# A change to a kernel

A Trainium2 kernel in raw Bass. Each change is traced through the code before it is run; then its result is given, and at the end why.

## The inputs

From the reference program:

~~~python
D_MODEL = 1024
BATCH = 1
SEQ = 512
DEPTH = 1
DEC_BATCH = 8
DEC_SEQ = 4
PAST_LEN = 2048
PAGE_SIZE = 128
LRU_WIDTH = D_MODEL // 2
LRU_BLOCKS = 8
LRU_BLOCK_W = LRU_WIDTH // LRU_BLOCKS
CONV_W = 4
RG_C = 8.0
ATTN_WIDTH = D_MODEL - LRU_WIDTH
HEAD_DIM = 64
N_HEADS = ATTN_WIDTH // HEAD_DIM
IDX_HEADS = 8
IDX_DIM = 64
TOPK_MAX = 256
QBLOCK = 128
D_FF = 4 * D_MODEL
ROPE_THETA = 10000.0
EPS = 1e-6
PROJ_SIZES = (LRU_WIDTH, LRU_WIDTH, ATTN_WIDTH, ATTN_WIDTH, ATTN_WIDTH, IDX_HEADS * IDX_DIM, IDX_DIM, IDX_HEADS)
D_IN_PROJ = sum(PROJ_SIZES)
kernel_name = 'hymba_rglru_dsa_step'
_drawn_inputs = setup_inputs
def setup_inputs(seed: int = 0) -> dict:
    key = jax.random.key(seed)
    ks = jax.random.split(key, 24)
    n_pages = PAST_LEN // PAGE_SIZE
    n_pool = (DEC_BATCH * n_pages * 5) // 4
    nrm = lambda k, shape, s: jax.random.normal(k, shape, jnp.float32) * s
    page_table = jax.random.permutation(ks[0], n_pool)[:DEC_BATCH * n_pages].reshape(DEC_BATCH, n_pages).astype(jnp.int32)
    u = jax.random.uniform(ks[1], (DEPTH, LRU_WIDTH), jnp.float32, 0.9, 0.999)
    a0 = u ** (1.0 / RG_C)
    lam = jnp.log(a0 / (1.0 - a0))
    return {
        'x_prompt': nrm(ks[2], (BATCH, SEQ, D_MODEL), 1.0),
        'x_sample': nrm(ks[3], (DEC_BATCH, DEC_SEQ, D_MODEL), 1.0),
        'cache_k': nrm(ks[4], (DEPTH, n_pool, PAGE_SIZE, N_HEADS, HEAD_DIM), 1.0),
        'cache_v': nrm(ks[5], (DEPTH, n_pool, PAGE_SIZE, N_HEADS, HEAD_DIM), 1.0),
        'cache_kidx': nrm(ks[6], (DEPTH, n_pool, PAGE_SIZE, IDX_DIM), 1.0),
        'state_h': nrm(ks[7], (DEPTH, DEC_BATCH, LRU_WIDTH), 0.5),
        'state_conv': nrm(ks[8], (DEPTH, DEC_BATCH, CONV_W - 1, LRU_WIDTH), 1.0),
        'page_table': page_table,
        'g_pre_mix': 1.0 + nrm(ks[9], (DEPTH, D_MODEL), 0.02),
        'w_in': nrm(ks[10], (DEPTH, D_MODEL, D_IN_PROJ), D_MODEL ** -0.5),
        'conv_w': nrm(ks[11], (DEPTH, CONV_W, LRU_WIDTH), CONV_W ** -0.5),
        'conv_b': nrm(ks[12], (DEPTH, LRU_WIDTH), 0.01),
        'w_a': nrm(ks[13], (DEPTH, LRU_BLOCKS, LRU_BLOCK_W, LRU_BLOCK_W), LRU_BLOCK_W ** -0.5),
        'b_a': nrm(ks[14], (DEPTH, LRU_WIDTH), 0.01),
        'w_i': nrm(ks[15], (DEPTH, LRU_BLOCKS, LRU_BLOCK_W, LRU_BLOCK_W), LRU_BLOCK_W ** -0.5),
        'b_i': nrm(ks[16], (DEPTH, LRU_WIDTH), 0.01),
        'lam': lam,
        'w_out': nrm(ks[17], (DEPTH, D_MODEL, D_MODEL), D_MODEL ** -0.5),
        'g_post_mix': 1.0 + nrm(ks[18], (DEPTH, D_MODEL), 0.02),
        'g_pre_ffn': 1.0 + nrm(ks[19], (DEPTH, D_MODEL), 0.02),
        'w_ff1': nrm(ks[20], (DEPTH, D_MODEL, D_FF), D_MODEL ** -0.5),
        'w_ff2': nrm(ks[21], (DEPTH, D_FF, D_MODEL), D_FF ** -0.5),
        'g_post_ffn': 1.0 + nrm(ks[22], (DEPTH, D_MODEL), 0.02),
    }
def setup_inputs(seed=0):
    import zlib
    import numpy as np
    out = dict(_drawn_inputs(seed))
    spreads = {}
    factors = {'b_a': 22.439, 'b_i': 8.0, 'g_post_mix': 10.704, 'g_pre_ffn': 39.181, 'g_post_ffn': 58.803}
    for name, (base, spread) in spreads.items():
        noise = np.random.default_rng([zlib.crc32(name.encode()), seed]).standard_normal(out[name].shape)
        drawn = base * np.exp(spread * noise) if base else spread * noise
        out[name] = __import__('jax').numpy.asarray(drawn.astype(out[name].dtype))
    for name, factor in factors.items():
        out[name] = (out[name] * factor).astype(out[name].dtype)
    return out
~~~

## The kernel

This version passes the check below. Parts that the changes do not touch are left out, as marked.

~~~python
from contextlib import ExitStack
import concourse.bass as bass
from concourse import mybir
P = 128
F32 = mybir.dt.float32
F32R = mybir.dt.float32r
I32 = mybir.dt.int32
ALU = mybir.AluOpType
ACT = mybir.ActivationFunctionType
AX_X = mybir.AxisListType.X
D_MODEL = 1024
SEQ = 512
DEC_BATCH = 8
DEC_SEQ = 4
NS = DEC_BATCH * DEC_SEQ
NT = SEQ + NS
HALF = NT // 2
PAST = 2048
# ... lines 19 to 21 left out
WIDTH = 512
CT = WIDTH // P
NH = 8
HD = 64
KT = D_MODEL // P
D_FF = 4 * D_MODEL
FT = D_FF // P
QB = SEQ // P
TOPK_P = min(256, SEQ // 4)
TOPK_S = min(256, (PAST + DEC_SEQ) // 4)
# ... lines 32 to 39 stand in the diff
TILE_SLOT = (0, 1, 0, 0, 0, 0, 1)
OUT_OF_REACH = -2.0 ** 100
TAKEN = -3e38
XW = 3 + SEQ + DEC_BATCH * (3 + DEC_SEQ)
SCALE = HD ** -0.5
IDX_SCALE = (HD ** -0.5) * (NH ** -0.5)
G_PRE_MIX, G_POST_MIX, G_PRE_FFN, G_POST_FFN = 0, 8, 16, 24
CONV_W0, CONV_B, B_A, B_I, LAM, H0, CONV0 = 32, 48, 52, 56, 60, 64, 96
# ... lines 48 to 56 stand in the diff
SLOTS = 4
V_ORDER = (4, 0, 1, 2, 3)
MID_VALUES = 19
NH_ORDER = (4, 5, 6, 7, 0, 1, 2, 3)
OUT_ORDER = ((0, 1, 2, 3, 4, 5, 6, 7), (0, 4, 5, 6, 7, 1, 2, 3))
# ... lines 62 to 69 stand in the diff
        def sem(name):
            return ctx.enter_context(nc.semaphore(name))
        bank = [ctx.enter_context(nc.psum_tensor(f"bank{i}", [P, 512], F32)) for i in range(8)]
# ... lines 73 to 76 left out
        def over(name, shape, place, offset, dt=F32R):
            return nc.alloc_sbuf_tensor_at(name, shape, dt, offset=start[place] + 4 * offset)
        regX = region("regX", [P, KT * NT])
        regR = region("regR", [P, KT * NT])
        regM = region("regM", [P, KT * NT])
        regQ = region("regQ", [P, KT * NT])
        wring = region("wring", [P, 2, 4096])
        arena = region("arena", [P, 17872])
        scp = region("scp", [P, 1152])
        qbd = region("qbd", [P, DEC_BATCH, CT, 32])
# ... lines 87 to 94 stand in the diff
        w_lo = [over(f"w_lo{s}", [P, PIECE], *raw_at[s]) for s in range(4)]
        w_hi = [over(f"w_hi{s}", [P, PIECE], *hi_at[s]) for s in range(4)]
# ... lines 97 to 113 left out
        kwrow = sb("kwrow", [P, 5, 72])
        wgate = sb("wgate", [P, 2, CT, P])
# ... lines 116 to 121 stand in the diff
        wm = sb("wm", [P, GRP, NS])
        newmask = sb("newmask", [P, NS])
        par = sb("par", [P, NPAR])
# ... lines 125 to 138 left out
        eps = sb("eps", [P, 1])
        root_eps = sb("root_eps", [P, 1])
        steps = sb("steps", [1, KSTEPS * 4], I32)
        stat = sb("stat", [P, 4, 4])
        sstat = sb("sstat", [P, GRP, 8])
        def tiles(region, n=KT):
            return region[:, 0:n * NT].rearrange("p (k t) -> p k t", t=NT)
        xT = tiles(regX)
        hnT = tiles(regR)
        mixT = tiles(regM)
        sqT = tiles(regQ)
# ... lines 150 to 156 stand in the diff
        spare = regM[:, 0:4 * NT]
        lists = spare[0:NS, 0:CHUNKS * TOPK_S].rearrange("q (c i) -> q c i", c=CHUNKS)
        merged = [spare[0:NS, (4 + 2 * i) * TOPK_S:(6 + 2 * i) * TOPK_S] for i in range(2)]
        above, upto = spare[:, 0:ROW], spare[:, ROW:2 * ROW]
        at = 0
# ... lines 162 to 174 left out
        kT = carve(CT * NT).rearrange("p (k t) -> p k t", t=NT)
# ... lines 176 to 178 left out
        kiT = carve(NT)
# ... lines 180 to 190 left out
        sinT = lx[:, 5 * NT:6 * NT]
        xcs = [lx[:, i * NT:(i + 1) * NT] for i in range(2)]
# ... lines 193 to 199 stand in the diff
        w_tile = [[wring[:, s, m * PIECE:(m + 1) * PIECE].rearrange("p (k c) -> p k c", k=KT) for m in range(CT)] for s in range(2)]
        w_value = wring[:, 1, :].rearrange("p (k c) -> p k c", k=KT)
        const_in = sem("const_in")
# ... lines 203 to 207 left out
        w_value_in = sem("w_value_in")
        kidx_in = [sem(f"kidx_in{g}") for g in range(GRP)]
# ... lines 210 to 216 stand in the diff
        gemm_ev = sem("gemm_ev")
        sq_even = sem("sq_even")
# ... lines 219 to 222 left out
        sq_rd = sem("sq_rd")
# ... lines 224 to 228 left out
        y_rd = sem("y_rd")
# ... lines 230 to 299 left out
        hn_lo_rd = sem("hn_lo_rd")
        piece_in = [sem(f"piece_in{s}") for s in range(4)]
        mix_hi_rd = sem("mix_hi_rd")
        mix_lo_rd = sem("mix_lo_rd")
        wo_hi_rd = sem("wo_hi_rd")
# ... lines 305 to 321 stand in the diff
            for m in tiles:
                eng.dma_start(wring[:, slot, m * PIECE:(m + 1) * PIECE], src[m]).then_inc(w_in[slot][m], 16)
        @block.sync
        def _(eng):
            for i in range(4):
                c = slice(i * 2 * NT, (i + 1) * 2 * NT)
                eng.dma_start(regX[:, c], xT_d[:, c]).then_inc(x_in[i], 16)
            load_tiles(eng, QI, range(CT))
            eng.dma_start(steps[:, :], steps_d).then_inc(steps_in, 16)
            eng.dma_start(pages[:, :, :], bass.AP(tensor=pages_d.tensor, offset=0, ap=[[4 * NPG // 2, 2], [0, HD], [1, 4 * NPG // 2]])).then_inc(const_in, 16)
            eng.dma_start(keyoff[:, :], keyoff_d).then_inc(const_in, 16)
            eng.dma_start(wkw, w_kw_d).then_inc(kw_in, 16)
# ... lines 334 to 339 stand in the diff
            load_tiles(eng, Q, range(CT))
            page_regs = [eng.alloc_register(f"page{b4}") for b4 in range(4)]
            def stream(s, slot, landed, table, freed, uses):
# ... lines 343 to 346 left out
                for b4 in range(4):
                    eng.dma_start(slot[:, b4, :], table[bass.ds(page[b4], 1), :, :].rearrange("a p c -> p (a c)")).then_inc(landed, 16)
# ... lines 349 to 373 left out
            values(3, 3, st_tr, 5)
# ... lines 375 to 404 stand in the diff
            steps = [0]
            def link(ins):
                steps[0] += 1
                ins.then_inc(pool_step, 1)
                eng.wait_ge(pool_step, steps[0])
            def gather(dst, rows, index, landed):
                eng.indirect_dma_start(dst, None, rows, bass.IndirectOffsetOnAxis(ap=index, axis=0)).then_inc(landed, 16)
# ... lines 412 to 414 left out
            nc.gpsimd.memset(scs[0:P - NS, CHUNK:ROW], OUT_OF_REACH).then_inc(pad_rd, 1)
# ... lines 416 to 444 left out
            for c in range(CT):
                eng.wait_ge(xc_rd, c + 1)
                nc.gpsimd.tensor_copy(pack[:, c, 0:3], xl[:, c, SEQ:SEQ + 3])
                nc.gpsimd.tensor_copy(pack[:, c, 3:27].rearrange("p (b t) -> p b t", t=3),
                                      xl[:, c, 3 + SEQ:XW].rearrange("p (b w) -> p b w", w=3 + DEC_SEQ)[:, :, DEC_SEQ:DEC_SEQ + 3]).then_inc(pk_rd, 1)
            eng.wait_ge(gemm_ev, E_WO)
            for m in range(CT):
                eng.dma_start(wring[:, 0, m * PIECE:(m + 1) * PIECE], w_out_d[m]).then_inc(out_in[m], 16)
            for c in range(CT):
                eng.wait_ge(scan_rd, c + 1)
                nc.gpsimd.tensor_copy(pack[:, c, 27:28], xl[:, c, SEQ - 1:SEQ])
                nc.gpsimd.tensor_copy(pack[:, c, 28:36], xl[:, c, SEQ:NT].rearrange("p (b t) -> p b t", t=DEC_SEQ)[:, :, DEC_SEQ - 1]).then_inc(pk_rd, 1)
            eng.wait_ge(pk_rd, 2 * CT)
            eng.dma_start(lru_d, pack[:, :, :]).then_inc(state_stored, 16)
            eng.wait_ge(v_mm, KSTEPS)
# ... lines 460 to 468 stand in the diff
            def link(ins):
                steps[0] += 1
                ins.then_inc(act_step, 1)
                eng.wait_ge(act_step, steps[0])
# ... lines 473 to 475 left out
            eng.dma_start(par[:, :], par_d).then_inc(par_in, 16)
# ... lines 477 to 481 left out
            def root_mean_square(norm):
                eng.wait_ge(ssq_mm, NORM[norm] + 1)
                eng.wait_ge(averager_rd, 1)
                out = rstd_in if norm == "in" else rstd
                for b, c in zip(NORMS[NORM[norm]][1], half_cols):
                    if b is not None:
                        nc.scalar.activation(out[:, c], bank[b][:, 0:HALF], ACT.Sqrt, bias=eps[:, 0:1]).then_inc(rms_rd, 1)
            root_mean_square("in")
            def rotary_tile(t, e, parts=P, scores=None):
                if t >= 2:
                    eng.wait_ge(rope_out, t - 1)
                for hf in range(2):
                    if scores:
                        sample_scores(scores + 2 * hf)
                    src = gemm_out(e + hf)
                    c = slice(hf * HALF, (hf + 1) * HALF)
                    nc.scalar.copy(raw[0:parts, t % 2, c], src[0:parts, 0:HALF])
                    for q in range(parts // 32):
                        last = nc.scalar.copy(swp[32 * q:32 * q + 32, t % 2, c], src[32 * (q ^ 1):32 * (q ^ 1) + 32, 0:HALF])
                    if parts == HD:
                        last = nc.scalar.copy(kw[HD:HD + NH, c], src[HD:HD + NH, 0:HALF])
# ... lines 503 to 740 left out
            def sample_heads_out():
                for g in range(GRP):
                    eng.wait_ge(so_tr, g + 1)
                    for m in range(CT):
                        for hh in range(2):
                            h = 2 * m + hh
                            src = bank[6 + g][HD * hh:HD * hh + HD, m * P:(m + 1) * P].rearrange("p (b h t) -> p b h t", b=4, h=NH)[:, :, h, :]
                            dst = mixT[HD * hh:HD * hh + HD, 4 + m, SEQ + 16 * g:SEQ + 16 * g + 16].rearrange("p (b t) -> p b t", b=4)
                            last = nc.scalar.copy(dst, src)
                    last.then_inc(so_ev, 1)
            def mixer_out(hf, i):
                src = gemm_out(E_WO + KT * hf + i)
# ... lines 753 to 755 left out
                nc.scalar.activation(sqT[:, m, c], src[:, 0:HALF], ACT.Square).then_inc(gemm_ev, 1)
            def residual_squares(hf, tiles_):
                for k in tiles_:
                    eng.wait_ge(x1_rd, hf * KT + k + 1)
                    nc.scalar.activation(sqT[:, k, half_cols[hf]], xT[:, k, half_cols[hf]], ACT.Square).then_inc(sq_rd, 1)
            def round_input(hf, tiles_):
                for k in tiles_:
                    eng.wait_ge(hn_f, hf * KT + k + 1)
                    nc.scalar.copy(hn_hi[:, k, half_cols[hf]], normed[:, k % 4, half_cols[hf]]).then_inc(hn_hi_rd, 1)
# ... lines 765 to 771 stand in the diff
                if m == 0:
# ... lines 773 to 798 left out
            round_input(0, range(4, KT))
            mixer_out(1, 6)
# ... lines 801 to 845 stand in the diff
            vec = nc.vector
            def link(ins):
                steps[0] += 1
                ins.then_inc(dve_step, 1)
                eng.wait_ge(dve_step, steps[0])
            vec.memset(eps[:, :], EPS)
            vec.memset(averager[:, :], 1.0 / D_MODEL).then_inc(averager_rd, 1)
# ... lines 853 to 859 left out
            def inverse_rms(norm):
                roots = roots_before(norm)
                for b, c in zip(NORMS[NORM[norm]][1], half_cols):
                    if b is not None:
                        roots += 1
                        eng.wait_ge(rms_rd, roots)
                        ins = vec.reciprocal(rstd[:, c], rstd[:, c])
                ins.then_inc(rstd_rd, 1)
                eng.wait_ge(rstd_rd, NORM[norm])
# ... lines 869 to 1145 left out
            def rest_of_piece(n):
                eng.wait_ge(w_hi_rd, n + 1)
                vec.tensor_tensor(w_lo[n % 4][:, :], w_raw[n % 4][:, :], w_hi[n % 4][:, :].bitcast(F32), ALU.subtract).then_inc(w_lo_rd, 1)
            def rest_of_input(hf, k):
                c = half_cols[hf]
                eng.wait_ge(hn_hi_rd, hf * KT + k + 1)
                vec.tensor_tensor(hn_lo[:, k, c], normed[:, k % 4, c], hn_hi[:, k, c].bitcast(F32), ALU.subtract).then_inc(hn_lo_rd, 1)
            def sum_of_squares(hf, landed, counts, first=1, last=KT, order=OUT_ORDER[0]):
                c, total = half_cols[hf], order[0]
                for k in range(first, last):
                    eng.wait_ge(landed, counts + k + 1)
                    ins = vec.tensor_tensor(sqT[:, total, c], sqT[:, total, c], sqT[:, order[k], c], ALU.add)
                    if k < KT - 1:
                        link(ins)
                if last == KT:
                    ins.then_inc(sum_rd, 1)
            def mark(ins):
                steps[0] += 1
                ins.then_inc(dve_step, 1)
                return steps[0]
            def residuals_and_squares(hf):
                c = half_cols[hf]
                total = sqT[:, 0, c]
                for k in range(KT + 3):
                    if k < KT:
                        now = mark(vec.tensor_tensor(oT[:, k, c], oT[:, k, c], rstd[:, c], ALU.mult))
                    if 1 <= k <= KT:
                        eng.wait_ge(dve_step, scaled)
                        vec.tensor_tensor(xT[:, k - 1, c], xT[:, k - 1, c], oT[:, k - 1, c], ALU.add).then_inc(x1_rd, 1)
                    scaled = now
                    if k >= 4:
                        eng.wait_ge(sq_rd, hf * KT + k - 2)
                        if k >= 5:
                            eng.wait_ge(dve_step, summed)
                        ins = vec.tensor_tensor(total, total, sqT[:, k - 3, c], ALU.add)
# ... lines 1181 to 1195 stand in the diff
                vec.tensor_tensor(xT[:, k, c], xT[:, k, c], oT[:, k, c], ALU.add).then_inc(x1_rd, 1)
            def normalized_input(hf, k):
                c = half_cols[hf]
                eng.wait_ge(x1_rd, (hf + 1) * KT)
                if k >= 4:
# ... lines 1201 to 1215 stand in the diff
            rest_of_piece(0)
            inverse_rms("x0")
# ... lines 1218 to 1222 left out
            rest_of_input(0, KT - 1)
            sum_of_squares(1, gemm_ev, E_WO + KT, last=6, order=OUT_ORDER[1])
# ... lines 1225 to 1260 stand in the diff
            def mean_square(norm, squares, k, first=0):
                for b, c in zip(NORMS[NORM[norm]][1], half_cols):
# ... lines 1263 to 1611 left out
            def mean_of_sum(norm, sums, total=0):
                eng.wait_ge(sum_rd, sums)
                for b, c in zip(NORMS[NORM[norm]][1], half_cols):
                    if b is not None:
                        ins = pe.matmul(bank[b][:, 0:HALF], averager[:, :], sqT[:, total, c], start=True, stop=True)
                ins.then_inc(ssq_mm, 1)
# ... lines 1618 to 1640 left out
            def three_passes(out, s, rhs_hi, rhs_lo, first, last, ready=None):
                passes = ((w_hi, rhs_hi), (w_hi, rhs_lo), (w_lo, rhs_hi))
                for k in range(KT):
                    if ready:
                        ready(k)
                    for i, (lhs, rhs) in enumerate(passes):
# ... lines 1647 to 1694 stand in the diff
    import concourse.bacc as bacc
    from concourse.bass_utils import run_bass_kernel_spmd as run
    f4 = np.float32
# ... lines 1698 to 1701 left out
    xT = tokens.T.reshape(KT, P, NT).transpose(1, 0, 2).reshape(P, KT * NT)
    def by_channel(x, *rest):
        return np.asarray(x).reshape(-1, P).T
    par = np.concatenate(
# ... lines 1706 to 1711 left out
    wi = a["w_in"][0]
# ... lines 1713 to 1720 stand in the diff
        for j in range(8):
# ... lines 1722 to 1724 left out
    half = HD // 2
# ... lines 1726 to 1738 left out
    steps = np.asarray(page_table).reshape(GRP, 4, NPG).transpose(0, 2, 1).reshape(1, KSTEPS * 4)
# ... lines 1740 to 1759 stand in the diff
    return (y[:SEQ].reshape(1, SEQ, D_MODEL), y[SEQ:].reshape(DEC_BATCH, DEC_SEQ, D_MODEL),
# ... lines 1761 to 1765 left out
~~~

## The check

Each version is built for the chip and then run in the instruction-level simulator with its race detector on. The run must end, and the outputs must be finite and agree with the reference within bounds. A version can fail by a data race, a semaphore race, a deadlock, NaN or inf, wrong values, a read of memory that it has not written, or a refusal by the build. The simulator fills memory that was never written with NaN and refuses most reads of bytes that still belong to an earlier tile.

## Change 1, to the kernel above

~~~diff
--- before.py
+++ after.py
@@ -32,8 +32,7 @@
 NKEY = PAST + NS
 GRP = DEC_BATCH // 4
 EPS = 1e-6
-NORMS = (("in", (4, 5)), ("mix0", (4, None)), ("x0", (5, None)), ("mix1", (None, 6)), ("x1", (None, 7)),
-         ("mlp0", (4, None)), ("mlp1", (None, 5)))
+NORMS = (("in", (4, 5)), ("mix0", (4, None)), ("x0", (5, None)), ("mix1", (None, 6)), ("x1", (None, 7)))
 NORM = {name: i for i, (name, _) in enumerate(NORMS)}
 RG_C = 8.0
 QI, Q, K, XL, GATE, OUT0, OUT1 = range(7)
@@ -48,9 +47,30 @@
 NPAR = 192
 E_QI, E_KW, E_Q, E_K, E_V, E_XL, E_GATE, E_WO, E_MIX = 0, 8, 10, 18, 26, 31, 39, 47, 63
 PIECE = KT * P
-PIECES = 2 * FT
-ROUND = FT + KT
 AHEAD = 3
+FIRST = 18
+PIECES = FT + FIRST
+TILES = 2 * FT
+def tiles_of(n):
+    if n < FIRST:
+        return [(n, n, 0)]
+    if n < FT:
+        return [(2 * n - FIRST, n, 0), (2 * n - FIRST + 1, n, 1)]
+    return [(FT - FIRST + n, n - FT, 1)]
+def tiles_until(n):
+    return tiles_of(n)[-1][0] + 1
+def tiles_for(k):
+    return tiles_until(k if k >= FIRST else FT + k)
+HALF_D = D_MODEL // 2
+K_ORDER = (*range(FIRST, FT), *range(FIRST))
+ITEMS = 2 * FT
+BATCH_ITEMS = 4
+QT = SEQ // P
+F_BANK = ((4, 5, 6, 7), (3, 1, 2, 4))
+NS_BANK = (0, 5)
+FOLD_BANK = (6, 7)
+TURN_AT = 2
+ROWS = 2 * QT + 2
 SCP_AT = {1: 0, 2: 256, 3: 640}
 KSTEPS = GRP * NPG
 ATT_UNITS = QB * NH
@@ -62,8 +82,8 @@
 CHUNKS = 4
 CHUNK = PAST // CHUNKS
 ROW = CHUNK + NS
-def build(nc, xT_d, par_d, w_in_d, w_value_d, w_kw_d, w_out_d, w_mlp_d, wgate_d, ck_d, cv_d, ci_d, steps_d, pages_d,
-          ident_d, rope_d, causal_d, ind_d, newmask_d, keyoff_d, yT_d, kT_d, v_d, kiT_d, lru_d):
+def build(nc, xT_d, par_d, w_in_d, w_value_d, w_kw_d, w_out_d, w1_d, w2_d, g_ffn_d, fold_d, wgate_d, ck_d, cv_d, ci_d, steps_d, pages_d,
+          ident_d, rope_d, causal_d, ind_d, newmask_d, keyoff_d, y_d, kT_d, v_d, kiT_d, lru_d):
     with ExitStack() as ctx:
         def sb(name, shape, dt=F32):
             return ctx.enter_context(nc.sbuf_tensor(name, shape, dt))
@@ -87,8 +107,18 @@
         lx = region("lx", [P, 6 * NT])
         hn_hi = over("hn_hi", [P, KT, NT], "regR", 0)
         hn_lo = over("hn_lo", [P, KT, NT], "regQ", 0)
-        h_hi = over("h_hi", [P, FT * HALF], "arena", 0)
-        h_lo = over("h_lo", [P, FT * HALF], "arena", FT * HALF)
+        hT = arena[:, 0:FT * NT].rearrange("p (k t) -> p k t", t=NT)
+        slot_at = [("regM", 0), ("regM", 4 * HALF_D), ("regR", 0), ("regR", 4 * HALF_D)]
+        hs_hi, hs_lo, v_hi, v_lo = ([over(f"{name}{s}", [P, HALF_D], slot_at[s][0], slot_at[s][1] + i * HALF_D) for s in range(4)]
+                                    for i, name in enumerate(("hs_hi", "hs_lo", "v_hi", "v_lo")))
+        w2_raw = [wring[:, 0, (4 + r) * HALF_D:(5 + r) * HALF_D] for r in range(4)] + [regQ[:, r * HALF_D:(r + 1) * HALF_D] for r in range(4)]
+        x1_tok = wring[:, 1, :].rearrange("p (t c) -> p t c", t=QT)
+        x1_new = wring[0:NS, 0, 0:D_MODEL]
+        g_ffn = wring[:, 0, D_MODEL:2 * D_MODEL]
+        fg = [regQ[:, 4 * HALF_D:8 * HALF_D].rearrange("p (t c) -> p t c", t=QT), regX[:, 0:4 * HALF_D].rearrange("p (t c) -> p t c", t=QT)]
+        squares_out = [regX[:, i * HALF_D:(i + 1) * HALF_D] for i in (4, 7)]
+        f_new = [regX[:, (5 + i) * HALF_D:(6 + i) * HALF_D] for i in range(2)]
+        fg_new = lx[0:NS, 0:D_MODEL]
         raw_at = (("scp", 0), ("wring", 4096), ("wring", 4096 + PIECE), ("wring", 0))
         hi_at = (("qbd", 0), ("wring", 4096 + 2 * PIECE), ("wring", 4096 + 3 * PIECE), ("wring", PIECE))
         w_raw = [over(f"w_raw{s}", [P, PIECE], *raw_at[s], dt=F32) for s in range(4)]
@@ -116,6 +146,7 @@
         ident = sb("ident", [P, P])
         averager = sb("averager", [P, P])
         causal = sb("causal", [P, P])
+        fold = sb("fold", [P, NS])
         ind = sb("ind", [P, GRP, P])
         ind_r = sb("ind_r", [P, GRP, P], F32R)
         wT = sb("wT", [NS, GRP, P])
@@ -150,7 +181,6 @@
         xgT = tiles(regM)
         cos_r, sin_r, rstd_in = (regQ[:, i * NT:(i + 1) * NT] for i in range(4, 7))
         oT = tiles(regR)
-        fT = tiles(regM)
         qiT, qT = (regQ[:, i * CT * NT:(i + 1) * CT * NT].rearrange("p (k t) -> p k t", t=NT) for i in range(2))
         S = regX[:, 0:GRP * NKEY].rearrange("p (g c) -> p g c", g=GRP)
         R = regM[:, 0:GRP * NKEY].rearrange("p (g c) -> p g c", g=GRP)
@@ -193,7 +223,7 @@
         gi, ga, dd, aa = (lx[:, i * NT:(i + 1) * NT] for i in range(2, 6))
         rstd = lx[:, 0:NT]
         normed = lx[:, NT:5 * NT].rearrange("p (s t) -> p s t", s=4)
-        relu_t, square_t = normed[:, 0:2, 0:HALF], normed[:, 2:4, 0:HALF]
+        relu_t = normed[:, 0:2, 0:HALF]
         half_cols = [slice(hf * HALF, (hf + 1) * HALF) for hf in range(2)]
         def roots_before(name):
             return sum(b is not None for n, banks in NORMS[:NORM[name]] for b in banks)
@@ -210,7 +240,6 @@
         kv_in = [sem(f"kv_in{i}") for i in range(SLOTS)]
         v_in = [sem(f"v_in{i}") for i in range(SLOTS)]
         x_again = sem("x_again")
-        first_stored = sem("first_stored")
         stored = sem("stored")
         state_stored = sem("state_stored")
         gemm_mm = sem("gemm_mm")
@@ -305,17 +334,28 @@
         wo_lo_rd = sem("wo_lo_rd")
         w_hi_rd = sem("w_hi_rd")
         w_lo_rd = sem("w_lo_rd")
-        piece_mm = sem("piece_mm")
+        tile_mm = sem("tile_mm")
         mlp_ev = sem("mlp_ev")
-        h_sq = sem("h_sq")
-        h_hi_rd = sem("h_hi_rd")
-        h_lo_rd = sem("h_lo_rd")
+        h_rd = sem("h_rd")
+        w2_in = [sem(f"w2_in{r}") for r in range(8)]
+        v_hi_rd = sem("v_hi_rd")
+        v_lo_rd = sem("v_lo_rd")
+        hs_hi_rd = sem("hs_hi_rd")
+        hs_lo_rd = sem("hs_lo_rd")
+        item_mm = sem("item_mm")
+        new_mm = sem("new_mm")
+        row_mm = sem("row_mm")
+        row_ev = sem("row_ev")
+        ss_rd = sem("ss_rd")
+        fg_rd = sem("fg_rd")
+        ss_sum = sem("ss_sum")
+        rms_f = sem("rms_f")
         sum_rd = sem("sum_rd")
         dve_step = sem("dve_step")
         act_step = sem("act_step")
         pool_step = sem("pool_step")
         block = ctx.enter_context(nc.Block())
-        N_CONST = 8
+        N_CONST = 9
         def load_tiles(eng, block, tiles):
             slot = TILE_SLOT[block]
             src = w_out_d[(block - OUT0) * CT:(block - OUT0 + 1) * CT] if block >= OUT0 else w_in_d[block * CT:(block + 1) * CT]
@@ -334,6 +374,7 @@
             eng.dma_start(lx[:, 4 * NT:6 * NT], rope_d).then_inc(const_in, 16)
             eng.dma_start(ident[:, :], ident_d).then_inc(const_in, 16)
             eng.dma_start(causal[:, :], causal_d).then_inc(const_in, 16)
+            eng.dma_start(fold[:, :], fold_d).then_inc(const_in, 16)
             eng.dma_start(ind[:, :, :], ind_d).then_inc(const_in, 16)
             eng.dma_start(newmask[P - NS:P, :], newmask_d).then_inc(const_in, 16)
             eng.dma_start(wgate[:, :, :, :], wgate_d).then_inc(const_in, 16)
@@ -375,30 +416,40 @@
             with eng.Fori(0, KSTEPS // SLOTS - 1) as i:
                 for j in range(SLOTS):
                     values(i * SLOTS + (SLOTS + j), j, v_mm, i * SLOTS + (j + 1))
-            def piece(s, n):
-                eng.dma_start(w_raw[s][:, :], w_mlp_d[bass.ds(n, 1), :, :].rearrange("a p c -> p (a c)")).then_inc(piece_in[s], 16)
+            def piece(n):
+                eng.dma_start(w_raw[n % 4][:, :], w1_d[n % FT]).then_inc(piece_in[n % 4], 16)
+            def second_weights(u):
+                eng.dma_start(w2_raw[u % 8], w2_d[u // FT, K_ORDER[u % FT]]).then_inc(w2_in[u % 8], 16)
             eng.wait_ge(pa_m, ATT_UNITS)
-            piece(0, 0)
+            piece(0)
             eng.wait_ge(gemm_mm, E_WO + 13)
-            piece(1, 1)
-            piece(2, 2)
+            piece(1)
+            piece(2)
             eng.wait_ge(gemm_mm, E_WO + 16)
-            piece(3, 3)
-            with eng.Fori(0, PIECES // 4 - 1) as i:
-                for s in range(4):
-                    eng.wait_ge(piece_mm, i * 4 + (s + 1))
-                    piece(s, i * 4 + (4 + s))
-            with eng.Fori(0, PIECES // 4) as i:
-                for s in range(4):
-                    eng.wait_ge(piece_mm, i * 4 + (PIECES - 3 + s))
-                    piece(s, i * 4 + s)
-            for k in range(KT):
-                eng.wait_ge(y_rd, KT + k + 1)
-                eng.dma_start(yT_d[:, k, half_cols[1]], xT[:, k, half_cols[1]]).then_inc(stored, 16)
+            piece(3)
+            for n in range(4, PIECES):
+                eng.wait_ge(tile_mm, tiles_until(n - 4))
+                piece(n)
+                if n == PIECES - 8:
+                    for u in range(4):
+                        second_weights(u)
+            eng.wait_ge(tile_mm, TILES)
+            for u in range(4, 8):
+                second_weights(u)
+            eng.dma_start(g_ffn, bass.AP(tensor=g_ffn_d.tensor, offset=0, ap=[[0, P], [1, D_MODEL]])).then_inc(const_in, 16)
+            for u in range(8, ITEMS):
+                if u % BATCH_ITEMS == 0:
+                    eng.wait_ge(new_mm, u // BATCH_ITEMS - 1)
+                second_weights(u)
+            for i, t in enumerate((0, None, 1, 2, 3)):
+                for cb in range(2):
+                    c = slice(cb * HALF_D, (cb + 1) * HALF_D)
+                    eng.wait_ge(y_rd, 2 * i + cb + 1)
+                    src, dst = (x1_new[:, c], y_d[SEQ:NT, c]) if t is None else (x1_tok[:, t, c], y_d[t * P:(t + 1) * P, c])
+                    eng.dma_start(dst, src).then_inc(stored, 16)
             eng.wait_ge(state_stored, 16 * 4)
             eng.wait_ge(ki_stored, 16)
-            eng.wait_ge(first_stored, 16 * KT)
-            eng.wait_ge(stored, 16 * KT)
+            eng.wait_ge(stored, 16 * 10)
         ci_rows = ci_d.rearrange("n d k -> (n d) k")
         @block.gpsimd
         def _(eng):
@@ -460,9 +511,6 @@
             eng.dma_start(regX[:, :], xT_d).then_inc(x_again, 16)
             eng.dma_start(v_d[0:SEQ, :].rearrange("(j p) c -> p j c", p=P), v[:, 0:4, :]).then_inc(state_stored, 16)
             eng.dma_start(v_d[SEQ:NT, :], v[0:NS, 4, :]).then_inc(state_stored, 16)
-            for k in range(KT):
-                eng.wait_ge(y_rd, k + 1)
-                eng.dma_start(yT_d[:, k, half_cols[0]], xT[:, k, half_cols[0]]).then_inc(first_stored, 16)
         @block.scalar
         def _(eng):
             steps = [0]
@@ -765,7 +813,7 @@
             def round_piece(n):
                 eng.wait_ge(piece_in[n % 4], 16 * (n // 4 + 1))
                 if n >= 4:
-                    eng.wait_ge(piece_mm, n - 3)
+                    eng.wait_ge(tile_mm, tiles_until(n - 4))
                 nc.scalar.copy(w_hi[n % 4][:, :], w_raw[n % 4][:, :]).then_inc(w_hi_rd, 1)
             for m in range(KT):
                 mixer_out(0, m)
@@ -801,45 +849,79 @@
             round_piece(1)
             mixer_out(1, 7)
             round_piece(2)
-            def hidden(half, j):
-                n, q, t = half * PIECES + j, half * ROUND + j, half * FT + j
-                eng.wait_ge(piece_mm, n + 1)
-                nc.scalar.activation(relu_t[:, t % 2, :], bank[q % 4][:, 0:HALF], ACT.Relu).then_inc(mlp_ev, 1)
+            def hidden(q, j, hf):
+                eng.wait_ge(tile_mm, q + 1)
+                if q >= 2:
+                    eng.wait_ge(h_rd, q - 1)
+                nc.scalar.activation(relu_t[:, q % 2, :], bank[q % 4][:, 0:HALF], ACT.Relu).then_inc(mlp_ev, 1)
                 eng.wait_ge(mlp_ev, q + 1)
-                if t >= 2:
-                    eng.wait_ge(h_lo_rd, t - 1)
-                nc.scalar.activation(square_t[:, t % 2, :], relu_t[:, t % 2, :], ACT.Square).then_inc(h_sq, 1)
-                eng.wait_ge(h_sq, t + 1)
-                nc.scalar.copy(h_hi[:, j * HALF:(j + 1) * HALF], square_t[:, t % 2, :]).then_inc(h_hi_rd, 1)
-            def output(half, m):
-                c = half_cols[half]
-                eng.wait_ge(piece_mm, half * PIECES + FT + 4 * m + 4)
-                src = bank[(half * ROUND + FT + m) % 4]
-                nc.scalar.activation(sqT[:, m, c], src[:, 0:HALF], ACT.Square)
-                nc.scalar.activation(fT[:, m, c], src[:, 0:HALF], ACT.Identity, scale=par[:, G_POST_FFN + m:G_POST_FFN + m + 1]).then_inc(mlp_ev, 1)
+                nc.scalar.activation(hT[:, j, half_cols[hf]], relu_t[:, q % 2, :], ACT.Square).then_inc(h_rd, 1)
+            def round_item(u):
+                k, s = K_ORDER[u % FT], u % 4
+                eng.wait_ge(w2_in[u % 8], 16 * (u // 8 + 1))
+                if u >= 4:
+                    eng.wait_ge(item_mm, u - 3)
+                elif u >= 2:
+                    eng.wait_ge(tile_mm, TILES)
+                nc.scalar.copy(v_hi[s][:, :], w2_raw[u % 8]).then_inc(v_hi_rd, 1)
+                eng.wait_ge(h_rd, tiles_for(k))
+                nc.scalar.copy(hs_hi[s][:, :], hT[:, k, 0:SEQ]).then_inc(hs_hi_rd, 1)
+            def residual_turned(i):
+                c = slice(i % 2 * HALF_D, (i % 2 + 1) * HALF_D)
+                eng.wait_ge(row_mm, i + 1)
+                dst, src = (x1_tok[:, i // 2, c], bank[1 + i % 2][:, :]) if i < 2 * QT else (x1_new[:, c], bank[1 + i % 2][0:NS, :])
+                nc.scalar.copy(dst, src).then_inc(row_ev, 1)
+            def sum_squares(i, src, out, n):
+                if i >= 2:
+                    eng.wait_ge(ss_rd, i - 1)
+                nc.scalar.activation(squares_out[i % 2][0:n, :], src, ACT.Square, accum_out=out).then_inc(ss_rd, 1)
+            def new_tokens_out(cb):
+                eng.wait_ge(new_mm, (cb + 1) * FT // BATCH_ITEMS)
+                nc.scalar.copy(f_new[cb], bank[NS_BANK[cb]][:, :]).then_inc(row_ev, 1)
+            def new_squares(cb):
+                eng.wait_ge(row_mm, ROWS + cb + 1)
+                sum_squares(4 + 2 * cb, bank[FOLD_BANK[cb]][0:NS, :], sstat[0:NS, 0, cb:cb + 1], NS)
+            def root_of_sum(i, place):
+                eng.wait_ge(ss_sum, i + 1)
+                nc.scalar.activation(place[:, 2:3], place[:, 2:3], ACT.Sqrt, bias=eps[0:place.shape[0], 0:1], scale=1.0 / D_MODEL).then_inc(rms_f, 1)
             eng.wait_ge(state_stored, 16 * 4)
-            for half in range(2):
-                for j in range(FT):
-                    hidden(half, j)
-                    round_piece(half * PIECES + j + AHEAD)
-                    if half == 0:
-                        if j == 0:
-                            root_mean_square("mix1")
-                        if 4 <= j < 12:
-                            residual_squares(1, range(j - 4, j - 3))
-                        if j == 14:
-                            root_mean_square("x1")
-                        if 17 <= j < 25:
-                            round_input(1, range(j - 17, j - 16))
-                    elif j == 0:
-                        root_mean_square("mlp0")
-                for i in range(FT):
-                    if i % 4 == 3:
-                        output(half, i // 4)
-                    n = half * PIECES + FT + i + AHEAD
-                    if n < 2 * PIECES:
-                        round_piece(n)
-            root_mean_square("mlp1")
+            for n in range(PIECES):
+                for tile in tiles_of(n):
+                    hidden(*tile)
+                if n + AHEAD < PIECES:
+                    round_piece(n + AHEAD)
+                if n == 0:
+                    root_mean_square("mix1")
+                if 3 <= n < 11:
+                    residual_squares(1, range(n - 3, n - 2))
+                if n == 12:
+                    root_mean_square("x1")
+                if 14 <= n < 18:
+                    round_input(1, range(2 * n - 28, 2 * n - 26))
+                if n >= PIECES - 3 and n < PIECES - 1:
+                    round_item(n - PIECES + 3)
+            for u in range(2, ITEMS):
+                if u == FT + 3:
+                    for t in range(QT):
+                        eng.wait_ge(item_mm, FT)
+                        sum_squares(t, bank[F_BANK[0][t]][:, :], stat[:, t, 0:1], P)
+                        if t == 1:
+                            new_tokens_out(0)
+                round_item(u)
+                i = u - TURN_AT - AHEAD
+                if 0 <= i < ROWS:
+                    residual_turned(i)
+                if u == FT + 6:
+                    new_squares(0)
+            new_tokens_out(1)
+            for i, t in enumerate((0, None, 1, 2, 3)):
+                if t is None:
+                    new_squares(1)
+                    root_of_sum(i, sstat[0:NS, 0, :])
+                else:
+                    eng.wait_ge(item_mm, ITEMS - BATCH_ITEMS + t + 1)
+                    sum_squares(5 + i, bank[F_BANK[1][t]][:, :], stat[:, t, 1:2], P)
+                    root_of_sum(i, stat[:, t, :])
         @block.vector
         def _(eng):
             steps = [0]
@@ -1181,15 +1263,6 @@
                         if k < KT + 2:
                             summed = mark(ins)
                 ins.then_inc(sum_rd, 1)
-            def last_results():
-                c = half_cols[1]
-                for k in range(KT + 1):
-                    if k < KT:
-                        now = mark(vec.tensor_tensor(fT[:, k, c], fT[:, k, c], rstd[:, c], ALU.mult))
-                    if k >= 1:
-                        eng.wait_ge(dve_step, scaled)
-                        vec.tensor_tensor(xT[:, k - 1, c], xT[:, k - 1, c], fT[:, k - 1, c], ALU.add).then_inc(y_rd, 1)
-                    scaled = now
             def residual(hf, k):
                 c = half_cols[hf]
                 link(vec.tensor_tensor(oT[:, k, c], oT[:, k, c], rstd[:, c], ALU.mult))
@@ -1201,15 +1274,23 @@
                     eng.wait_ge(hn_lo_rd, hf * KT + k - 3)
                 vec.scalar_tensor_tensor(out=normed[:, k % 4, c], in0=xT[:, k, c], scalar=par[:, G_PRE_FFN + k:G_PRE_FFN + k + 1],
                                          in1=rstd[:, c], op0=ALU.mult, op1=ALU.mult).then_inc(hn_f, 1)
-            def rest_of_hidden(half, j):
-                t = half * FT + j
-                at = slice(j * HALF, (j + 1) * HALF)
-                eng.wait_ge(h_hi_rd, t + 1)
-                vec.tensor_tensor(h_lo[:, at], square_t[:, t % 2, :], h_hi[:, at].bitcast(F32), ALU.subtract).then_inc(h_lo_rd, 1)
-            def final(half, k):
-                c = half_cols[half]
-                link(vec.tensor_tensor(fT[:, k, c], fT[:, k, c], rstd[:, c], ALU.mult))
-                vec.tensor_tensor(xT[:, k, c], xT[:, k, c], fT[:, k, c], ALU.add).then_inc(y_rd, 1)
+            def rest_of_item(u):
+                k, s = K_ORDER[u % FT], u % 4
+                eng.wait_ge(v_hi_rd, u + 1)
+                vec.tensor_tensor(v_lo[s][:, :], w2_raw[u % 8], v_hi[s][:, :].bitcast(F32), ALU.subtract).then_inc(v_lo_rd, 1)
+                eng.wait_ge(hs_hi_rd, u + 1)
+                vec.tensor_tensor(hs_lo[s][:, :], hT[:, k, 0:SEQ], hs_hi[s][:, :].bitcast(F32), ALU.subtract).then_inc(hs_lo_rd, 1)
+            def weighted(dst, src, cb, n):
+                vec.tensor_tensor(dst, src, g_ffn[0:n, cb * HALF_D:(cb + 1) * HALF_D], ALU.mult).then_inc(fg_rd, 1)
+            def results(i, place, squares, tiles_, x1):
+                eng.wait_ge(ss_rd, squares)
+                vec.tensor_tensor(place[:, 2:3], place[:, 0:1], place[:, 1:2], ALU.add).then_inc(ss_sum, 1)
+                eng.wait_ge(rms_f, i + 1)
+                link(vec.reciprocal(place[:, 3:4], place[:, 2:3]))
+                eng.wait_ge(fg_rd, 5 + i + 1)
+                for cb in range(2):
+                    out = x1[:, cb * HALF_D:(cb + 1) * HALF_D]
+                    vec.scalar_tensor_tensor(out=out, in0=tiles_[cb], scalar=place[:, 3:4], in1=out, op0=ALU.mult, op1=ALU.add).then_inc(y_rd, 1)
             sum_of_squares(0, gemm_ev, E_WO)
             inverse_rms("mix0")
             residuals_and_squares(0)
@@ -1225,36 +1306,45 @@
             rest_of_piece(1)
             sum_of_squares(1, gemm_ev, E_WO + KT, first=6, order=OUT_ORDER[1])
             rest_of_piece(2)
-            for half in range(2):
-                for j in range(FT):
-                    if half == 0:
-                        if j == 2:
-                            inverse_rms("mix1")
-                        if 3 <= j < 11:
-                            residual(1, j - 3)
-                        if 6 <= j < 13:
-                            sum_of_squares(1, sq_rd, KT, first=j - 5, last=j - 4)
-                        if j == 15:
-                            inverse_rms("x1")
-                        if 16 <= j < 24:
-                            normalized_input(1, j - 16)
-                        if 18 <= j < 26:
-                            rest_of_input(1, j - 18)
-                    else:
-                        if j == 2:
-                            inverse_rms("mlp0")
-                        if 3 <= j < 11:
-                            final(0, j - 3)
-                    rest_of_hidden(half, j)
-                    rest_of_piece(half * PIECES + j + AHEAD)
-                for i in range(FT):
-                    if i % 4 == 3 and i > 3:
-                        sum_of_squares(half, mlp_ev, half * ROUND + FT, first=i // 4, last=i // 4 + 1)
-                    n = half * PIECES + FT + i + AHEAD
-                    if n < 2 * PIECES:
-                        rest_of_piece(n)
-            inverse_rms("mlp1")
-            last_results()
+            for n in range(PIECES):
+                if n == 1:
+                    inverse_rms("mix1")
+                if 2 <= n < 10:
+                    residual(1, n - 2)
+                if 4 <= n < 11:
+                    sum_of_squares(1, sq_rd, KT, first=n - 3, last=n - 2)
+                if n == 13:
+                    inverse_rms("x1")
+                if 14 <= n < 18:
+                    normalized_input(1, 2 * n - 28)
+                    normalized_input(1, 2 * n - 27)
+                if 15 <= n < 19:
+                    rest_of_input(1, 2 * n - 30)
+                    rest_of_input(1, 2 * n - 29)
+                if n + AHEAD < PIECES:
+                    rest_of_piece(n + AHEAD)
+                if n >= PIECES - 3 and n < PIECES - 1:
+                    rest_of_item(n - PIECES + 3)
+            for u in range(2, ITEMS):
+                if u == FT + 3:
+                    eng.wait_ge(const_in, 16 * (N_CONST + 1))
+                    eng.wait_ge(item_mm, FT)
+                    eng.wait_ge(row_ev, ROWS)
+                    for t in range(QT):
+                        weighted(fg[0][:, t, :], bank[F_BANK[0][t]][:, :], 0, P)
+                rest_of_item(u)
+                if u == FT + 6:
+                    eng.wait_ge(row_mm, ROWS + 1)
+                    weighted(fg_new[:, 0:HALF_D], bank[FOLD_BANK[0]][0:NS, :], 0, NS)
+            for i, t in enumerate((0, None, 1, 2, 3)):
+                if t is None:
+                    eng.wait_ge(row_mm, ROWS + 2)
+                    weighted(fg_new[:, HALF_D:D_MODEL], bank[FOLD_BANK[1]][0:NS, :], 1, NS)
+                    results(i, sstat[0:NS, 0, :], 5 + i + 1, [fg_new[:, 0:HALF_D], fg_new[:, HALF_D:D_MODEL]], x1_new)
+                else:
+                    eng.wait_ge(item_mm, ITEMS - BATCH_ITEMS + t + 1)
+                    weighted(fg[1][:, t, :], bank[F_BANK[1][t]][:, :], 1, P)
+                    results(i, stat[:, t, :], 5 + i + 1, [fg[0][:, t, :], fg[1][:, t, :]], x1_tok[:, t, :])
         @block.tensor
         def _(eng):
             pe = nc.tensor
@@ -1647,48 +1737,85 @@
                         ins = pe.matmul(out, lhs[s][:, k * P:(k + 1) * P], rhs(k), start=(first and k == 0 and i == 0),
                                         stop=(last and k == KT - 1 and i == 2))
                 return ins
-            def hidden_tile(half, j, s, evacuated=True, ready=None):
-                c = half_cols[half]
-                eng.wait_ge(w_lo_rd, j + (half * PIECES + 1))
-                if evacuated:
-                    eng.wait_ge(mlp_ev, j + (half * ROUND - 3))
-                three_passes(bank[s][:, 0:HALF], s, lambda k: hn_hi[:, k, c], lambda k: hn_lo[:, k, c], True, True, ready).then_inc(piece_mm, 1)
-            def output_tile(half, m, s):
-                for p in range(4):
-                    eng.wait_ge(w_lo_rd, m * 4 + (half * PIECES + FT + p + 1))
-                    eng.wait_ge(h_lo_rd, half * FT + KT * (p + 1))
-                    if p == 0:
-                        eng.wait_ge(mlp_ev, m + (half * ROUND + FT - 3))
-                    def part(h):
-                        return lambda k: h[:, (p * KT + k) * HALF:(p * KT + k + 1) * HALF]
-                    three_passes(bank[s][:, 0:HALF], p, part(h_hi), part(h_lo), p == 0, p == 3).then_inc(piece_mm, 1)
+            def hidden_tile(n, q, hf, ready=None):
+                c = half_cols[hf]
+                eng.wait_ge(w_lo_rd, n + 1)
+                if q >= 4:
+                    eng.wait_ge(mlp_ev, q - 3)
+                three_passes(bank[q % 4][:, 0:HALF], n % 4, lambda k: hn_hi[:, k, c], lambda k: hn_lo[:, k, c], True, True, ready).then_inc(tile_mm, 1)
             eng.wait_ge(gemm_ev, E_MIX)
-            for j in range(16):
-                if j == 0:
-                    hidden_tile(0, 0, 0, False, lambda k: eng.wait_ge(hn_lo_rd, k + 1))
+            for n in range(PIECES):
+                for q, j, hf in tiles_of(n):
+                    if (n, hf) == (0, 0) or (n, hf) == (FIRST, 1):
+                        hidden_tile(n, q, hf, lambda k: eng.wait_ge(hn_lo_rd, hf * KT + k + 1))
+                    else:
+                        hidden_tile(n, q, hf)
+                if n == 0:
                     mean_of_sum("mix1", 3, total=OUT_ORDER[1][0])
-                else:
-                    hidden_tile(0, j, j % 4, j >= 4)
-                if j == 13:
+                if n == 11:
                     mean_of_sum("x1", 4)
-            with eng.Fori(0, FT // 4 - 4) as i:
-                for s in range(4):
-                    hidden_tile(0, i * 4 + (16 + s), s)
-            with eng.Fori(0, KT // 4) as i:
-                for s in range(4):
-                    output_tile(0, i * 4 + s, s)
-            eng.wait_ge(hn_lo_rd, 2 * KT)
-            for j in range(4):
-                hidden_tile(1, j, j)
-                if j == 0:
-                    mean_of_sum("mlp0", 5)
-            with eng.Fori(0, FT // 4 - 1) as i:
-                for s in range(4):
-                    hidden_tile(1, i * 4 + (4 + s), s)
-            with eng.Fori(0, KT // 4) as i:
-                for s in range(4):
-                    output_tile(1, i * 4 + s, s)
-            mean_of_sum("mlp1", 6)
+            def item_products(u, t):
+                cb, i = divmod(u, FT)
+                s, at = u % 4, slice(t * P, (t + 1) * P)
+                for n, (lhs, rhs) in enumerate(((hs_hi, v_hi), (hs_lo, v_hi), (hs_hi, v_lo))):
+                    ins = pe.matmul(bank[F_BANK[cb][t]][:, :], lhs[s][:, at], rhs[s][:, :], start=(i == 0 and n == 0), stop=(i == FT - 1 and n == 2))
+                return ins
+            def item_ready(u):
+                eng.wait_ge(v_lo_rd, u + 1)
+                eng.wait_ge(hs_lo_rd, u + 1)
+            def new_token_products(b):
+                cb = BATCH_ITEMS * b // FT
+                eng.wait_ge(v_lo_rd, BATCH_ITEMS * (b + 1))
+                eng.wait_ge(hs_lo_rd, BATCH_ITEMS * (b + 1))
+                first, last = (BATCH_ITEMS * x % FT == 0 for x in (b, b + 1))
+                if b == FT // BATCH_ITEMS:
+                    eng.wait_ge(ss_rd, 2)
+                    eng.wait_ge(fg_rd, 2)
+                for q in range(BATCH_ITEMS):
+                    u = BATCH_ITEMS * b + q
+                    ins = pe.matmul(bank[NS_BANK[cb]][NS * q:NS * q + NS, :], hT[:, K_ORDER[u % FT], SEQ:NT], w2_raw[u % 8], start=first, stop=last)
+                ins.then_inc(new_mm, 1)
+            def fold_new_tokens(cb):
+                eng.wait_ge(row_ev, ROWS + cb + 1)
+                if cb == 0:
+                    eng.wait_ge(ss_rd, 4)
+                    eng.wait_ge(fg_rd, 4)
+                pe.matmul(bank[FOLD_BANK[cb]][0:NS, :], fold[:, :], f_new[cb], start=True, stop=True).then_inc(row_mm, 1)
+            def turn_residual(i):
+                if i >= 2:
+                    eng.wait_ge(row_ev, i - 1)
+                at = slice(i // 2 * P, (i // 2 + 1) * P) if i < 2 * QT else slice(SEQ, NT)
+                n = P if i < 2 * QT else NS
+                for j in range(4):
+                    ins = pe.transpose(bank[1 + i % 2][0:n, j * P:(j + 1) * P], xT[:, i % 2 * 4 + j, at], ident[:, :])
+                ins.then_inc(row_mm, 1)
+            for u in range(ITEMS - BATCH_ITEMS):
+                item_ready(u)
+                for t in range(QT):
+                    if u == FT and t == 1:
+                        eng.wait_ge(row_ev, ROWS)
+                    if u == FT and t == 3:
+                        eng.wait_ge(ss_rd, 1)
+                        eng.wait_ge(fg_rd, 1)
+                    ins = item_products(u, t)
+                ins.then_inc(item_mm, 1)
+                if u == TURN_AT:
+                    eng.wait_ge(mlp_ev, TILES)
+                if 0 <= u - TURN_AT < ROWS:
+                    turn_residual(u - TURN_AT)
+                if u % BATCH_ITEMS == BATCH_ITEMS - 1:
+                    new_token_products(u // BATCH_ITEMS)
+                if u == FT + 4:
+                    fold_new_tokens(0)
+            new_token_products(ITEMS // BATCH_ITEMS - 1)
+            for t in range(QT):
+                for u in range(ITEMS - BATCH_ITEMS, ITEMS):
+                    if t == 0:
+                        item_ready(u)
+                    ins = item_products(u, t)
+                ins.then_inc(item_mm, 1)
+                if t == 0:
+                    fold_new_tokens(1)
 def kernel(x_prompt, x_sample, cache_k, cache_v, cache_kidx, state_h, state_conv, page_table, g_pre_mix, w_in, conv_w,
            conv_b, w_a, b_a, w_i, b_i, lam, w_out, g_post_mix, g_pre_ffn, w_ff1, w_ff2, g_post_ffn):
     import numpy as np
@@ -1713,8 +1840,8 @@
     part = {n: wi[:, 512 * i:512 * (i + 1)] for i, n in enumerate(["xl", "gate", "q", "k", "v", "qi"])}
     w_in_tiles = np.concatenate([blocks(part[n], P) for n in ("qi", "q", "k", "xl", "gate")])
     w1 = blocks(a["w1"][0], P)
-    w2 = a["w2"][0].reshape(4, KT, P, KT, P).transpose(3, 0, 2, 1, 4).reshape(FT, P, PIECE)
-    w_mlp = np.concatenate([w1, w2], axis=0)
+    w2 = a["w2"][0].reshape(FT, P, 2, HALF_D).transpose(2, 0, 1, 3)
+    fold = np.tile(np.eye(NS, dtype=f4), (4, 1))
     w_kw = wi[:, 3072:3144].reshape(KT, P, 72).transpose(1, 0, 2)
     wgate = np.zeros((P, 2, CT, P), f4)
     for n, w in enumerate((a["w_a"][0], a["w_i"][0])):
@@ -1740,20 +1867,19 @@
     pages = np.asarray(page_table)[4:].reshape(4, 2, NPG // 2).transpose(1, 0, 2).reshape(2, -1)
     arrays = {
         "xT": xT, "par": par, "w_in": w_in_tiles, "w_value": blocks(part["v"], 512)[0], "w_kw": w_kw, "w_out": blocks(a["w_out"][0], P),
-        "w_mlp": w_mlp, "wgate": wgate,
+        "w1": w1, "w2": w2, "g_ffn": np.asarray(g_post_ffn).reshape(1, D_MODEL), "fold": fold, "wgate": wgate,
         "ck": ck, "cv": a["cv"][0].reshape(NPOOL, PAGE, WIDTH), "ci": a["ci"][0].transpose(0, 2, 1), "steps": steps, "pages": pages,
         "ident": np.eye(P, dtype=f4), "rope": rope, "causal": causal, "ind": ind, "newmask": newmask, "keyoff": keyoff,
     }
     arrays = {f"in_{k}": np.ascontiguousarray(x) for k, x in arrays.items()}
     nc = bacc.Bacc("TRN2", target_bir_lowering=False, num_devices=1)
     args = [nc.dram_tensor(k, x.shape, mybir.dt.from_np(x.dtype), kind="ExternalInput").ap() for k, x in arrays.items()]
-    outs = [(P, KT, NT), (P, CT, NT), (NT, WIDTH), (HD, NT), (P, CT, 36)]
+    outs = [(NT, D_MODEL), (P, CT, NT), (NT, WIDTH), (HD, NT), (P, CT, 36)]
     for i, shape in enumerate(outs):
         args.append(nc.dram_tensor(f"out_{i}", shape, F32, kind="ExternalOutput").ap())
     build(nc, *args)
     r = run(nc, [arrays], core_ids=[0]).results[0]
-    yT, kT, v, kiT, lru = (r[f"out_{i}"] for i in range(len(outs)))
-    y = yT.transpose(2, 1, 0).reshape(NT, D_MODEL)
+    y, kT, v, kiT, lru = (r[f"out_{i}"] for i in range(len(outs)))
     k = kT.transpose(2, 1, 0).reshape(NT, WIDTH)
     ki = kiT.T
     st = lru.transpose(2, 1, 0).reshape(36, WIDTH)
~~~

### Trace

1. Hunks in order.
- NORMS loses mlp0/mlp1. Constants FIRST=18, PIECES=50, TILES=64, K_ORDER and bank tables appear.
- `build` takes w1, w2, g_ffn and fold, and writes y_d token-major.
- h_hi/h_lo become fp32 `hT` in arena. Item slots go in regM/regR. w2_raw goes in wring slot 0 and regQ. x1_tok, x1_new, g_ffn, fg, squares_out, f_new and fg_new overlay dead regions. `fold` and new semaphores are added, and N_CONST is 9.
- Sync: pieces unrolled, w2 stream, g_ffn, ten y stores. Gpsimd: first-half stores removed.
- Scalar: hidden, round_item, residual_turned, sums, roots. Vector: rest_of_item, weighted, results. Tensor: hidden_tile, item and new-token products, turns, fold.
- Host: w2 split by column halves, fold matrix, y taken directly.

2. Tile numbering. `tiles_of`: n=17 gives q=17; n=18 gives 18,19; n=31 gives 44,45; n=32 gives 46; n=49 gives 63. All 64 appear once. `tiles_for(18)`=20 and `tiles_for(0)`=47, which is q=46 plus one. K_ORDER starts at 18, whose halves are complete first.

3. Arena. hT needs 32*544=17408 of 17872 columns, the old h_hi plus h_lo span. Scalar keeps `eng.wait_ge(state_stored, 16 * 4)`. Any order between hT and the kiT store is in lines left out; the overwritten span is unchanged.

4. Half-1 normalisation. Vector n=1 inverts mix1 after scalar n=0. Residual k runs at n=k+2, scalar squares at n=k+3, and vector sums k=1..7 at n=4..10. The last raises sum_rd to 4. PE n=11 multiplies and scalar n=12 takes the root. Vector n=13 inverts. Could normalized_input(1,4) at n=16 stall? It needs hn_lo_rd 9, given at n=15. At n=17, k=7 needs 12, given at n=16. PE tile 19 needs hn_lo_rd 16. Vector n=18 gives it before rest_of_piece(21), so scalar n=18 is not circularly blocked. normed half 1 and relu_t (half 0 columns) are disjoint.

5. Pieces. piece(n) waits `tile_mm, tiles_until(n - 4)`, after the last reader of w_lo/w_hi[n%4]. Bank q%4 is reused under `mlp_ev, q - 3`, which covers tile q-4. piece_in[n%4] reaches 16*(n//4+1) with one transfer in flight.

6. Item slots. Slots 0 and 1 lie in regM, while regR holds hn_hi. Items 0 and 1 are rounded at n=47 and 48, while hidden tiles still read hn_hi, but only in regM. u=2 waits `tile_mm, TILES` before touching regR. u>=4 waits item_mm u-3, so item u-4 is finished. PE waits v_lo_rd and hs_lo_rd, which chain to scalar and h_rd.

7. w2 stream. Items 0..3 go to wring columns 2048..4095, clear of raw3 (0..1023) and hi3 (1024..2047). Items 4..7 go to regQ after TILES, when hn_lo is dead. u=8 waits new_mm 1 (items 0..3 read), u=60 waits new_mm 14 (items 52..55). Each w2_in has one transfer outstanding. g_ffn overwrites hi3 after TILES.

8. Constants. The printed DMAs are pages, keyoff, rope, ident, causal, fold, ind, newmask and wgate: nine. g_ffn is the tenth, and vector waits 160. Is fold ordered before PE reads it? `eng.wait_ge(fg_rd, 4)` follows vector's 160 wait, which closes it.

9. Residual turns. PE runs i=0..9 at u=2..11 in banks 1 and 2, after mlp_ev 64. Scalar reads i at u=i+5. Turn 5 on PE (u=7) needs row_ev 4, from scalar u=8, which needs w2 item 8, which needs new_mm 1, made after item 3. No cycle. Turn 9 needs scalar u=12 and new_mm 2, made after item 7. regX is overwritten only at u=35, after row_mm 10 was waited at scalar u=14.

10. Accumulation. Banks 4..7 hold column half 0 to u=31, and banks 3,1,2,4 hold half 1 from u=32. New tokens use bank 0 and then 5, each q in its own 32-partition quadrant. The Trainium skill's PSUM page says a `first_mm` clears the bank on the quadrants written, so four starts do not clear each other. No other group starts in an open bank: turns use 1,2 and folds use 6,7.

11. Second column. At u=32, t=1 waits row_ev 10. t=3 waits ss_rd 1 and fg_rd 1, both from u=35 work on scalar and vector. Those need item_mm 32 after round_item(34), which needs item_mm 31; w2 items 33 and 34 need new_mm 7. Progress holds. b=8 into bank 5 waits ss_rd 2 and fg_rd 2. fold 0 at u=36 waits ss_rd 4, fg_rd 4 and row_ev 11. New_tokens_out(0) needs new_mm 8, already made.

12. Tail. PE does batch 15 and then t=0 (item_mm 61). Fold 1 needs row_ev 12, which scalar gives before waiting 61. ss_rd: 4 sums, 5 after new_squares(0), 6 at i=0, 7 at i=1; `results` waits 5+i+1. fg_rd has the same counts. y_rd rises by two per group and sync waits 2i+cb+1. Ten stores give 160.

13. Values. `fold` sums the four quadrants. w2 reshaped to (half, k, P, 512) matches `w2_d[u // FT, K_ORDER[...]]`. Squares use unweighted f; g multiplies fg; the root has scale 1/1024 and eps. fg_new (lx 0..1023) overlays rstd and relu, both dead. fg[1], squares_out and f_new occupy disjoint columns 0..2047, 2048 and 3584, and 2560..3583.

14. Shared bank reads. After item_mm 32, scalar reads `bank[F_BANK[0][t]]` for squares while vector's `weighted` reads the same bank; nothing orders the two. The same holds for folds and for the last half. The skill's PSUM page says ScalarE-read against VectorE-read on one bank and quadrant raises PSUM_COLLISION on silicon. Does it fail this check? Neither access writes, so the bytes are order-independent; a detector of conflicting writes sees nothing. Whether the simulator counts read pairs is not shown by the code. This remains open.

15. Operands. Vector takes one PSUM input with g_ffn in SBUF. hs/v pairs are both F32R. hT and w2_raw share the raw region type, whose declaration is left out. The `fold` tensor adds 128 bytes. Semaphores rise by 17; the old total is partly unseen.

16. Weighing. Slots, counts and banks close in every traced trip, without a deadlock. The riskiest new access is the paired read of banks 4..7. Writers are fenced off it by `ss_rd`/`fg_rd`, yet the reads are not fenced from each other. The forecast is a pass, with an unordered bank conflict as the main alternative.

Verdict before the run: it passes the check (chance of passing: 60 in 100).

### Result

The version failed with a data race.

~~~text
PsumBankConflict: PSUM bank conflict (core 0): DVE READ(bank4) and the earlier Activation READ(bank4) both use PSUM bank 4, partitions 0-31, and nothing orders them: the earlier instruction is Activation instruction #772 and engine DVE is only synchronized with Activation instructions through #771.
Prior Instruction I-3128 : ACT Activation wait:S[item_mm]>=32 out=[dt.float32@regX_set+2048:[[4352, 128], [1, 512]], dt.float32@stat_set:[[16, 128], [1, 1]]] in=[dt.float32@bank4_set:[[512, 128], [1, 512]], 0, 1, 0] func=ActivationFunctionType.Square  update:S[ss_rd]++1
Current Instruction I-4823 : DVE TensorTensor wait:S[row_ev]>=10 out=[dt.float32@regQ_set+2048:[[4352, 128], [1, 512]]] in=[dt.float32@bank4_set:[[512, 128], [1, 512]], dt.float32@wring_set+1024:[[8192, 128], [1, 512]]] op=AluOpType.mult  update:S[fg_rd]++1
~~~

## Trying a fix

Step 14 found this: ACT #772, the squares of bank 4, and DVE I-4823, `weighted`, read it unordered; DVE's knowledge stops at #771. A repair must make each `weighted` wait for the matching `ss_rd`, in both column halves and both folds, because `results` waits too late.

~~~diff
--- before.py
+++ after.py
@@ -1332,16 +1332,20 @@
                     eng.wait_ge(row_ev, ROWS)
                     for t in range(QT):
+                        eng.wait_ge(ss_rd, t + 1)
                         weighted(fg[0][:, t, :], bank[F_BANK[0][t]][:, :], 0, P)
                 rest_of_item(u)
                 if u == FT + 6:
                     eng.wait_ge(row_mm, ROWS + 1)
+                    eng.wait_ge(ss_rd, 5)
                     weighted(fg_new[:, 0:HALF_D], bank[FOLD_BANK[0]][0:NS, :], 0, NS)
             for i, t in enumerate((0, None, 1, 2, 3)):
                 if t is None:
                     eng.wait_ge(row_mm, ROWS + 2)
+                    eng.wait_ge(ss_rd, 5 + i + 1)
                     weighted(fg_new[:, HALF_D:D_MODEL], bank[FOLD_BANK[1]][0:NS, :], 1, NS)
                     results(i, sstat[0:NS, 0, :], 5 + i + 1, [fg_new[:, 0:HALF_D], fg_new[:, HALF_D:D_MODEL]], x1_new)
                 else:
                     eng.wait_ge(item_mm, ITEMS - BATCH_ITEMS + t + 1)
+                    eng.wait_ge(ss_rd, 5 + i + 1)
                     weighted(fg[1][:, t, :], bank[F_BANK[1][t]][:, :], 1, P)
                     results(i, stat[:, t, :], 5 + i + 1, [fg[0][:, t, :], fg[1][:, t, :]], x1_tok[:, t, :])
~~~

Each square now finishes before Vector reads its bank: counts 1 to 4, then 5 for fold 0, then 6 to 10 in the tail. Scalar's squares wait on PE products and earlier squares, never on the matching `fg_rd`, so the new waits should close no cycle; `new_tokens_out(0)` between squares needs only batch 7. No space or semaphore is added. A later fault in the tail, hidden so far, is the main risk. Chance of passing: 83 in 100.

The patched version passed the check.

The run confirms that the square's read and the weighting of each output bank are now ordered, and the check meets no second fault in the tail; the patched version was not run on a chip. The patch cures the fault and gives up the overlap of the two engines' reads of one bank. All four waits were run together, so the fold and second-half hunks are not proven singly. The older `ss_rd` wait in `results` is now redundant. The "must" of the try is too strong: squares that wait for the matching `fg_rd` would order the same pairs the other way round, though that was not run. Its list of waits is also short: in the tail each square after the first comes behind `root_of_sum`, which waits for VectorE's `ss_sum` of the group before, and that earlier group closes no cycle.

## Why change 1 failed

The rule that decides the case is in the Trainium skill's PSUM page: two engines on one bank and quadrant at once collide, read against read included. A wait that both readers share does not order them. Before the change ScalarE alone read each output bank, for the square and for the weighted copy, in `output`.

On a chip an overlap is harmful too: the page reports error 1004 and wrong data in colliding reads. Whether these two overlap there is not run.

The trace in hindsight. Step 14 found the exact pair and even the page's rule, and left open whether the simulator counts read pairs. Its "Neither access writes, so the bytes are order-independent" holds for two reads one after the other, but not for two at once, where the page says that readers mostly get wrong data. The result settles the open question: it reports a `PsumBankConflict` between two reads. Step 16 then weighed the finding as open, although no printed line ordered the pair and the forecast should have followed it. Its "Slots, counts and banks close in every traced trip" is false of the banks, by step 14's own finding.

The step was right that the fold banks and the last half share the exposure: both engines wait `row_mm` 11 or 12 there, or the same `item_mm` value. The patched version orders each of these places by `ss_rd`. The `ss_rd`/`fg_rd` waits on TensorE, cited in step 16, only fence TensorE's next writes. These counts recheck: ten turns, a net 17 more semaphores (22 added, 5 removed), `new_mm` 14 at u=60.

To carry over. When a change lets ScalarE and VectorE both read one PSUM bank and quadrant, look for a wait, direct or through a chain of other waits, by one on the other's completed read; a shared wait on TensorE's semaphore does not order them, and two unordered reads are refused as a bank conflict although neither writes.
